# A change to a kernel

A Trainium2 kernel in raw Bass. Each change is traced through the code before it is run; then its result is given, and at the end why.

## The inputs

From the reference program:

~~~python
D_MODEL = 1024
BATCH = 1
SEQ = 256
DEPTH = 2
GRID_W = 64
HEAD_DIM = 64
ROPE_THETA = 10000.0
PLE_DIM = 256
NORM_EPS = 1e-6
NEG_INF = -1e30
Q_BLOCK = 128
A_HEADS = 4
A_Q_RANK = 256
A_KV_RANK = 128
A_NOPE = 64
A_ROPE = 32
A_V = 64
B_HEADS = 4
B_KV_HEADS = 2
C_PATTERNS = ((128, 1), (512, 4), (2048, 16))
C_HEADS_PER_GROUP = 4
C_BLOCK = 64
D_HEADS = 4
D_KV_HEADS = 2
D_HALF_WINDOW = 128
D_BLOCK = 128
N_BRANCHES = 4
BRANCH_WIDTH = 256
A_COLS = A_Q_RANK + A_KV_RANK + A_ROPE
B_COLS = (B_HEADS + 2 * B_KV_HEADS) * HEAD_DIM
C_COLS = len(C_PATTERNS) * 3 * C_HEADS_PER_GROUP * HEAD_DIM
D_COLS = (D_HEADS + 2 * D_KV_HEADS) * HEAD_DIM
GATE_COLS = N_BRANCHES * D_MODEL
IN_COLS = A_COLS + B_COLS + C_COLS + D_COLS + GATE_COLS
SPLIT_POINTS = (A_COLS, A_COLS + B_COLS, A_COLS + B_COLS + C_COLS, A_COLS + B_COLS + C_COLS + D_COLS)
D_FF = 4096
N_EXPERTS = 8
TOP_K = 2
MOE_FF = 3584
MOE_BLOCK = 128
N_DENSE = (DEPTH + 1) // 2
N_MOE = DEPTH // 2
def setup_inputs(seed: int = 0) -> dict:
    key = jax.random.key(seed)
    ks = iter(jax.random.split(key, 32))
    f32 = jnp.float32
    def w(shape, fan_in):
        return jax.random.normal(next(ks), shape, f32) * (fan_in ** -0.5)
    def gain(shape):
        return 1.0 + 0.05 * jax.random.normal(next(ks), shape, f32)
    return {
        "x": jax.random.normal(next(ks), (BATCH, SEQ, D_MODEL), f32),
        "p": jax.random.normal(next(ks), (DEPTH, BATCH, SEQ, PLE_DIM), f32),
        "w_in": w((DEPTH, D_MODEL, IN_COLS), D_MODEL),
        "a_qa_g": gain((DEPTH, A_Q_RANK)),
        "a_kva_g": gain((DEPTH, A_KV_RANK)),
        "a_w_uq": w((DEPTH, A_Q_RANK, A_HEADS * (A_NOPE + A_ROPE)), A_Q_RANK),
        "a_w_ukv": w((DEPTH, A_KV_RANK, A_HEADS * (A_NOPE + A_V)), A_KV_RANK),
        "b_q_g": gain((DEPTH, HEAD_DIM)),
        "b_k_g": gain((DEPTH, HEAD_DIM)),
        "d_sink": 0.5 * jax.random.normal(next(ks), (DEPTH, D_HEADS), f32),
        "w_branch": w((DEPTH, N_BRANCHES, BRANCH_WIDTH, D_MODEL), BRANCH_WIDTH),
        "w_out": w((DEPTH, D_MODEL, D_MODEL), D_MODEL),
        "mix_pre_g": gain((DEPTH, D_MODEL)),
        "mix_post_g": gain((DEPTH, D_MODEL)),
        "ffn_pre_g": gain((DEPTH, D_MODEL)),
        "ffn_post_g": gain((DEPTH, D_MODEL)),
        "ffn_w_gate": w((N_DENSE, D_MODEL, D_FF), D_MODEL),
        "ffn_w_up": w((N_DENSE, D_MODEL, D_FF), D_MODEL),
        "ffn_w_down": w((N_DENSE, D_FF, D_MODEL), D_FF),
        "router_w": w((N_MOE, D_MODEL, N_EXPERTS), D_MODEL),
        "router_b": 0.01 * jax.random.normal(next(ks), (N_MOE, N_EXPERTS), f32),
        "moe_w_gate": w((N_MOE, N_EXPERTS, D_MODEL, MOE_FF), D_MODEL),
        "moe_w_up": w((N_MOE, N_EXPERTS, D_MODEL, MOE_FF), D_MODEL),
        "moe_w_down": w((N_MOE, N_EXPERTS, MOE_FF, D_MODEL), MOE_FF),
        "ple_w_proj": w((DEPTH, PLE_DIM, D_MODEL), PLE_DIM),
        "ple_w_gate": w((DEPTH, D_MODEL, D_MODEL), D_MODEL),
        "ple_post_g": gain((DEPTH, D_MODEL)),
    }
def setup_inputs(seed=0):
    import zlib
    import numpy as np
    out = dict(_drawn_inputs(seed))
    spreads = {}
    factors = {'d_sink': 3.395, 'router_b': 8.0}
    for name, (base, spread) in spreads.items():
        noise = np.random.default_rng([zlib.crc32(name.encode()), seed]).standard_normal(out[name].shape)
        drawn = base * np.exp(spread * noise) if base else spread * noise
        out[name] = __import__('jax').numpy.asarray(drawn.astype(out[name].dtype))
    for name, factor in factors.items():
        out[name] = (out[name] * factor).astype(out[name].dtype)
    return out
~~~

## The kernel

This version passes the check below. Parts that the changes do not touch are left out, as marked.

~~~python
from contextlib import ExitStack
import numpy as np
import concourse.bass as bass
from concourse import mybir
ALU = mybir.AluOpType
ACT = mybir.ActivationFunctionType
AX = mybir.AxisListType
F32 = mybir.dt.float32
F32R = mybir.dt.float32r
I32 = mybir.dt.int32
P = 128
D_MODEL, SEQ, DEPTH = 1024, 256, 2
NT = SEQ // P
NK = D_MODEL // P
# ... lines 15 to 29 left out
RING = 6
SLOT = 2048
WORK = 26432
# ... lines 33 to 62 left out
        half = dim // 2
# ... lines 64 to 74 left out
WIDE_Z = [(B0, 512), (A0, B0 - A0), (D0, 512), (C0, 512)]
NARROW_Z = [(c, 256) for c in range(C0 + 512, D0, 256)]
def mixer_steps():
    zn = [("z", s) for s in NARROW_Z]
    steps = [("z", WIDE_Z[0]), ("norm_b",)] + [("z", s) for s in WIDE_Z[1:3]] + [("square_a",), ("z", WIDE_Z[3])]
# ... lines 80 to 86 left out
    for j, (b, h) in enumerate(heads):
# ... lines 88 to 103 left out
        if b == "C" and not last_of_branch:
            steps += [("more", j + 1) + heads[j + 1]]
        if item:
            steps += [("swap", item)]
        if last_of_branch and j + 1 < len(heads):
            steps += [("score", j + 1) + heads[j + 1]]
    steps += [("fill", u) for u in range(fill, 32)]
    return steps
# ... lines 112 to 127 left out
def pv_places():
    after = {}
    for n, s in enumerate(MIXER):
# ... lines 131 to 133 left out
        after[n] = n
        if follows[0] in ("swap", "more", "score"):
# ... lines 136 to 154 left out
def statistics():
# ... lines 156 to 162 left out
    return {k: n for n, k in enumerate(order)}
STAT = statistics()
def exchange_uses():
# ... lines 166 to 171 left out
    for layer in range(DEPTH):
# ... lines 173 to 192 left out
        if layer % 2:
            for t in range(NT):
# ... lines 195 to 197 left out
                if t == 0:
                    add(layer, "proj", 0, 0)
                    add(layer, "proj", 0, 1)
            add(layer, "rank")
        else:
            for t, half in ((0, 0), (0, 1), (1, 0), (1, 1)):
                add(layer, "proj", t, half)
    return {u: n for n, u in enumerate(uses)}, beside_units
def exchange_banks():
    last, bank_of, prior = {0: None, 1: None, 2: None}, [], []
    before_units = {}
    for (layer, *name), n in USE.items():
# ... lines 210 to 212 left out
        bank = UP if name == ["proj", 1, 1] else min(allowed, key=lambda b: -1 if last[b] is None else last[b])
# ... lines 214 to 225 left out
    def __init__(self, sem, at=0):
        self.sem, self.at = sem, at
# ... lines 228 to 236 left out
        return X_COUNT(DEPTH - 1, 1, 0) + 2 * t + half
    return X_COUNT(DEPTH - 1, 1, 0) + 2 * NT + (t and 1 + half)
HALF_SQUARES = {(0, "ple", 1): 0, (DEPTH - 1, "fpost", 0): 1, (DEPTH - 1, "ple", 1): 2}
HALVES = [slice(0, 512), slice(512, 1024)]
def PARAMS(layer):
    return 16 * (11 * (layer + 1) + 3)
def wait_from(eng, sem, value):
    if not isinstance(value, int) or value > 0:
        eng.wait_ge(sem, value)
# ... lines 246 to 251 stand in the diff
        self.down_done, self.first_tile_done = sem("ff_down_done"), sem("ff_down_first_tile_done")
class ExpertPass:
    def __init__(self, sem, tag, slots, loads0):
        self.slots, self.loads0 = slots, loads0
        self.first_row = 0 if tag == "moe" else N_EXPERTS
        self.up_gate_hi, self.up_gate_split = sem(f"{tag}_up_gate_hi_ready"), sem(f"{tag}_up_gate_split")
        self.up_gate_used = sem(f"{tag}_up_gate_used")
        self.down_hi, self.down_split = sem(f"{tag}_down_hi_ready"), sem(f"{tag}_down_split")
        self.silu_ready = sem(f"{tag}_silu_ready")
        self.hidden_ready, self.turned = sem(f"{tag}_hidden_ready"), sem(f"{tag}_hidden_turned")
# ... lines 262 to 278 left out
def ring_plan():
    plan, at, loops = {}, 0, {}
    for layer in range(DEPTH):
        for s in MIXER:
# ... lines 283 to 286 left out
            if s[0] == "fill" and s[1] % 8 == 0:
                b = BRANCH_ID[BRANCH_ORDER[s[1] // 8]]
                for i in range(4):
                    plan[at] = (layer, "gate", b, i)
# ... lines 291 to 305 left out
FF_BLOCKS = 2 * CW // P
# ... lines 307 to 310 left out
def trunk(nc, args):
# ... lines 312 to 316 left out
    with ctx:
# ... lines 318 to 325 left out
        def sem(name):
            return ctx.enter_context(nc.semaphore(name))
# ... lines 328 to 333 left out
        hT = sb("hT", [P, NK, SEQ])
        work_at = place[0]
        work = sb("work", [P, WORK])
        def rounded(name, at, shape):
            return nc.alloc_sbuf_tensor_at(name, shape, F32R, offset=work_at + 4 * at)
# ... lines 339 to 346 left out
        rtr_w = sb("rtr_w", [P, NK, 8])
# ... lines 348 to 364 left out
        def carve(start=0):
            at = [start]
            def take(n):
                at[0] += n
                assert at[0] <= WORK
                return work[:, at[0] - n:at[0]]
# ... lines 371 to 379 left out
        take(NK * SEQ)
        oT = take(NK * SEQ)
        post_tmp = oT.rearrange("p (t d) -> p t d", t=NT)
        oT = oT.rearrange("p (b s) -> p b s", b=NK)
# ... lines 384 to 392 left out
        zT_hi = nc.alloc_sbuf_tensor_at("zT_hi", [P, NK, SEQ], F32R, offset=hT_at)
        zT_lo = rounded("zT_lo", 13376, [P, NK, SEQ])
        z_hi_w = rounded("z_hi_w", 15424, [P, 2, SLOT])
        on_qa, on_heads, on_kc = [rounded(f"narrow_hi{at}", at, [P, NK, CW]) for at in (7488, 16448, 19520)]
        NARROW_HI = [on_qa, on_kc, on_heads, on_kc, on_heads, on_kc, on_heads]
        gate_hi_low = rounded("gate_hi_low", 12096, [P, 2, 512])[:, :, :]
        gate_hi_b = rounded("gate_hi_b", 0, [P, NT, GATE0])[:, :, B0:C0]
        late_gate_hi = rounded("late_gate_hi", 1024, [P, 3, 2, 512])
        up_gate_hi_w = rounded("up_gate_hi_w", 0, [P, 4, SLOT])
        ple_tmp = work[:, 2048:4096].rearrange("p (t d) -> p t d", t=NT)
        weight_hi_w = rounded("weight_hi_w", 5120, [P, 4, SLOT])
        junk = work[:, 4096:4096 + D_MODEL]
        down_hi_w = rounded("down_hi_w", 8192, [P, 2, SLOT])
        down_lo_w = rounded("down_lo_w", 12288, [P, 2, SLOT])
        hidden_hi = rounded("hidden_hi", 16384, [P, 4, SEQ])
        hidden_lo = rounded("hidden_lo", 17408, [P, 4, SEQ])
        first_gate_lo = nc.alloc_sbuf_tensor_at("first_gate_lo", [P, SLOT], F32R, offset=cn_at + 4 * CONST_AT["mask"])
        take = carve(18432)
        hidden = take(2 * SEQ)
        silu = take(4 * SEQ)
# ... lines 413 to 421 stand in the diff
        back_sb = work[:, 13312:17408].rearrange("p (t n d) -> p t n d", t=NT, n=2)
        take = carve(25088)
        p_sb = take(NT * PLE_DIM).rearrange("p (t c) -> p t c", t=NT)
        pleT = take(2 * SEQ).rearrange("p (k s) -> p k s", k=2)
        halved = hT[:, :, :].rearrange("p k s -> p (k s)").rearrange("p (t d) -> p t d", t=NT)
        halved_1 = work[:, 25088:26112]
        first_part = p_sb.rearrange("p t c -> p (t c)")
        second_part = work[:, 19456:19968]
        ple_hi_0 = rounded("ple_hi_0", 0, [P, SLOT])
        fsum, second_rows = xn, work[:, 23040:25088].rearrange("p (t d) -> p t d", t=NT)
        last_y_hi, last_y_lo = rounded("last_y_hi", 25088, [P, D_MODEL]), rounded("last_y_lo", 22016, [P, D_MODEL])
        last_spread = rounded("last_spread", 18432 + 6 * SEQ, [P, SEQ])
        proj_w = work[:, 13376:15424].rearrange("p (k c) -> p k c", k=2)
# ... lines 435 to 451 left out
        ps = ctx.enter_context(nc.psum_tensor("ps", [P, 8, 512], F32))
        O_BANK = ps[:, 3, 0:SEQ].rearrange("p (h s) -> p h s", h=2)
        def acc(t):
            return ps[:, 4 + 2 * t:6 + 2 * t, :]
        GATE_BANK, TURN_BANK, UP_BANK, SPREAD_BANK = (ps[:, b, :] for b in range(4))
        BACK = [ps[:, 2:4, :], ps[:, 6:8, :]]
        GATHER = [ps[:, 6, :], ps[:, 7, :]]
# ... lines 459 to 485 left out
        half_ple_done, half_gate, half_prod, half_rows = [sem(f"second_tile_first_half_{n}") for n in ("ple", "gate", "product", "rows")]
# ... lines 487 to 506 left out
        ffn = FeedForward(sem)
# ... lines 508 to 513 left out
        def expert_lo(run, b, j):
            if run is main_pass and isinstance(b, int) and (b, j) == (0, 0):
# ... lines 516 to 519 left out
        def turn_banks(layer, kind, t):
            return ps[:, 0:2, :] if (layer, kind, t) == (DEPTH - 1, "xt", 0) else acc(t)
        def product_parts(parts, weights):
            return list(enumerate(((parts[0], weights[0]), (parts[0], weights[1]), (parts[1], weights[0]))))
# ... lines 524 to 533 left out
        def stream_slot(layer, n):
# ... lines 535 to 537 left out
            return WHERE[(layer, "gate", BRANCH_ID[BRANCH_ORDER[order]], c // 2)], c % 2
        def stream_part(slot, n, pair):
            if n < len(NARROW_Z):
                return slot.rearrange("p (k c) -> p k c", k=NK)[:, :, pair]
# ... lines 542 to 552 left out
        def released(pos):
# ... lines 554 to 557 left out
            if kind == "gate":
# ... lines 559 to 567 left out
        def _(sp):
            w_in_v = [w_in[l].rearrange("(k p) c -> p k c", p=P) for l in range(DEPTH)]
            def load(pos, after_over=False):
# ... lines 571 to 594 left out
                if prior >= 0:
# ... lines 596 to 601 left out
                    elif kind == "ple":
                        n = r[0]
                        if n == 2:
                            sp.wait_ge(ffn.down_split, 2 * FF_BODIES - 1)
                        else:
                            sp.wait_ge(ffn.gu_ready, N_FFN_BLOCKS - (2 if n < 2 else 0))
# ... lines 608 to 613 left out
            def loop_ended(run):
                if run is ffn:
                    sp.wait_ge(ffn.gu_ready, N_FFN_BLOCKS)
                    sp.wait_ge(ffn.down_split, 2 * FF_BODIES)
# ... lines 618 to 620 left out
            def ffn_loads(body):
                for i in range(2):
                    for j in range(3):
# ... lines 624 to 628 left out
                        elif j < 2:
                            sp.wait_ge(ffn.gu_ready, (body - 1) * FF_BLOCKS + 2 * (i + 1))
                        else:
                            sp.wait_ge(ffn.down_split, (body - 1) * 2 + i + 1)
# ... lines 633 to 688 left out
            for layer in range(DEPTH):
# ... lines 690 to 703 left out
                else:
                    all_expert_loads(main_pass)
                    sp.wait_ge(overflow_ready, 1)
                    more = sp.value_load(overflow[0:1, 0:1], min_val=0, max_val=1)
# ... lines 708 to 722 left out
        def _(pool):
# ... lines 724 to 778 left out
            for layer in range(DEPTH):
# ... lines 780 to 809 left out
                if layer % 2:
# ... lines 811 to 824 left out
                    more = pool.value_load(overflow[0:1, 0:1], min_val=0, max_val=1)
# ... lines 826 to 841 left out
        def _(pe):
            mm = nc.tensor.matmul
# ... lines 844 to 848 left out
            def emptied(layer, *name):
                pe.wait_ge(ex_done, USE[(layer,) + name] + 1)
# ... lines 851 to 857 left out
            def wide_product(layer, bank, i, half, t):
# ... lines 859 to 861 left out
                hi, lo = [a.rearrange("p (k c) -> p k c", k=4) for a in (z_hi_w[:, half, :], ring_lo[:, pos % RING, :])]
                for k in range(4):
                    for n, (a, b) in product_parts((zT_hi, zT_lo), (hi, lo)):
                        m = mm(bank[:, 0:w], a[:, 4 * half + k, t * P:(t + 1) * P], b[:, k, 0:w],
# ... lines 866 to 882 left out
            def split_product(layer, kind, i, t, halves=range(2)):
                pos = WHERE[(layer, kind, i)]
                pe.wait_ge(weight_split, weight_number(layer, kind, i) + 1)
                hi, lo = [w.rearrange("p (k c) -> p k c", k=2) for w in (weight_place(layer, kind, i), ring_lo[:, pos % RING, :])]
                for k in range(2):
                    for n, (a, w) in enumerate(((hT_hi, hi), (hT_hi, lo), (hT_lo, hi))):
                        for half in halves:
                            m = mm(acc(t)[:, half, :], a[:, 2 * i + k, t * P:(t + 1) * P], w[:, k, half * 512:(half + 1) * 512],
                                   start=(i == k == n == 0), stop=(i == 3 and k == 1 and n == 2))
                return m
            def gate_part(layer, u, t):
# ... lines 894 to 896 left out
                hi, lo = gate_hi(u), stream_lo(layer, len(NARROW_Z) + u)
                for k in range(2):
                    for n, (a, w) in product_parts((zT_hi, zT_lo), (hi, lo)):
                        m = mm(ps[:, 6 + t, :], a[:, 2 * kp + k, t * P:(t + 1) * P], w[:, k, :],
                               start=(kp == k == n == 0), stop=(kp == GROUP - 1 and k == 1 and n == 2))
                return m
            def up_part(layer, group, t):
# ... lines 904 to 914 left out
                bank = ps[:, 3 if last else UP, :]
                for k in range(2):
                    m = mm(bank, oT[:, 2 * branch + k, t * P:(t + 1) * P], wb[:, k, blk * 512:(blk + 1) * 512],
# ... lines 918 to 926 left out
            def swap(layer, item):
# ... lines 928 to 943 left out
                for u, g in enumerate(groups):
                    bank = bank_for(layer, "swap", item, u)
                    for i, b in enumerate(g):
# ... lines 947 to 961 left out
            def score(layer, j, b, h, g):
                n = SETS * layer + SET0[j] + g
                wait_from(pe, score_read, n)
                for i in range(1 + g):
                    for t in range(NT):
                        q, k = score_operands(b, h, g + i, t)
                        to = ps[:, 4 + t, i * P:(i + 1) * P] if g else ps[:, 4 + t, 0:SEQ]
                        m = mm(to, q, k, start=True, stop=True)
# ... lines 970 to 976 left out
            def head_values(layer, j, b, h):
# ... lines 978 to 980 left out
                for g in range(NSETS[b]):
                    emptied(layer, "turn", j, g)
                    n = SETS * layer + SET0[j] + g
                    for i in range(2):
                        for t in range(NT):
                            v = values(b, h, 0, i) if g == 0 else values(b, h, 1 + i, t)
                            m = mm(O_BANK[t * HD:(t + 1) * HD, h % 2, :], v, pT[:, n % NPT, i, t * P:(t + 1) * P],
                                   start=(g == i == 0), stop=(g == NSETS[b] - 1 and i == 1))
                    m.then_inc(pv_done, 1)
# ... lines 990 to 1006 stand in the diff
                    if j in (0, 2):
                        pe.wait_ge(ffn.down_split, 2 * body + j // 2 + 1)
                    jj = j % 4
                    down_product(acc, tiles, jj, first, last).then_inc(done, 1)
                if more == "end":
                    gate_up(0)
                    down(-1)
                    for j in range(FF_BLOCKS - 1):
                        gate_up(j + 1)
                        down(j, tiles=(0,), done=ffn.first_tile_done)
                    down(FF_BLOCKS - 1, tiles=(0,), done=ffn.first_tile_done, last=True)
# ... lines 1018 to 1024 left out
                if more is not None:
                    down(-1)
                gate_up(1)
                down(0, first=more is None)
# ... lines 1029 to 1032 left out
            def down_product(to, tiles, j, first, last):
                hi, lo = [w[:, j // 2, :].rearrange("p (k c) -> p k c", k=2) for w in (down_hi_w, down_lo_w)]
                for t in tiles:
                    for n, (a, w) in enumerate(((hidden_hi, hi), (hidden_hi, lo), (hidden_lo, hi))):
                        for half in range(2):
                            m = mm(to(t)[:, half, :], a[:, j, t * P:(t + 1) * P],
                                   w[:, j % 2, half * 512:(half + 1) * 512], start=first and n == 0, stop=last and n == 2)
                return m
            def turn_tokens(run, e):
                pe.wait_ge(run.rows_in, 16 * (e if run is main_pass else e + 1))
# ... lines 1043 to 1047 left out
            def gather_first(run):
                pe.wait_ge(first_picked, 1)
                pe.wait_ge(xn_done, 2 * NT * DEPTH)
                for half in range(2):
                    for i in range(4):
                        c = (4 * half + i) * P
                        for t in range(NT):
                            m = mm(GATHER[half][:, i * P:(i + 1) * P], xn[:, t, c:c + P], pick[:, t, :],
                                   start=(t == 0), stop=(t == NT - 1))
                    m.then_inc(run.gathered, 1)
            def expert_turn(run, b):
                pe.wait_ge(run.hidden_ready, b + 1)
# ... lines 1060 to 1071 left out
            def expert_chunk(run):
                def chunk(b, e, c):
                    no_chunk_before = isinstance(b, int) and b == 0
                    no_expert_before = isinstance(e, int)
                    def product(bank, j):
# ... lines 1077 to 1080 left out
                        hi = up_gate_hi_w[:, j, :].rearrange("p (k c) -> p k c", k=4)
                        lo = expert_lo(run, b, j).rearrange("p (k c) -> p k c", k=4)
                        for k in range(4):
                            for n, (xs, w) in enumerate(((tokens_hi, hi), (tokens_hi, lo), (tokens_lo, hi))):
                                m = mm(bank, xs[:, 4 * half + k, :], w[:, k, :], start=(half == k == n == 0),
                                       stop=(half == 1 and k == 3 and n == 2))
                        m.then_inc(run.up_gate_used, 1)
                    wait_from(pe, run.silu_ready, b)
# ... lines 1089 to 1101 left out
                    wait_from(pe, run.hidden_ready, b)
# ... lines 1103 to 1105 left out
            def experts(run):
                if run is main_pass:
# ... lines 1108 to 1111 left out
            def last_down(run):
                last = ALL_CHUNKS - 1
                expert_turn(run, last)
                if run is main_pass:
# ... lines 1116 to 1118 left out
            def down_by_halves(run, b):
                pe.wait_ge(run.turned_split, b + 1)
                for half in range(2):
                    for j in range(E_BLOCKS):
                        if half == 0 and j % 2 == 0:
                            pe.wait_ge(run.down_split, 2 * b + j // 2 + 1)
                        hi, lo = [w[:, j // 2, :].rearrange("p (k c) -> p k c", k=2) for w in (down_hi_w, down_lo_w)]
                        for n, (a, w) in enumerate(((hidden_hi, hi), (hidden_hi, lo), (hidden_lo, hi))):
                            m = mm(acc(0)[:, half, :], a[:, j, 0:P], w[:, j % 2, half * 512:(half + 1) * 512],
# ... lines 1128 to 1134 left out
            def spread_last():
                pe.wait_ge(last_spread_ready, 1)
                for half in range(2):
                    pe.wait_ge(last_split, half + 1)
                    for t in range(NT):
                        for n, y in enumerate((last_y_hi, last_y_lo)):
                            m = mm(BACK[t][:, half, :], last_spread[:, t * P:(t + 1) * P], y[:, half * 512:(half + 1) * 512],
# ... lines 1142 to 1187 left out
            for layer in range(DEPTH):
                if layer == 0:
                    turn_split_tile(layer, "pre", xn, 0)
                for step_number, s in enumerate(MIXER):
                    if s[0] == "z":
                        c, w = s[1]
                        if s[1] in WIDE_Z:
                            i = WIDE_Z.index(s[1])
                            banks = [bank_for(layer, "z", c, t) for t in range(NT)]
                            if i == 0:
# ... lines 1198 to 1202 left out
                                wide_product(layer, banks[0], i, 1, 0).then_inc(ex_ready, 1)
# ... lines 1204 to 1214 left out
                        else:
# ... lines 1216 to 1218 left out
                            hi, lo = NARROW_HI[n], stream_lo(layer, n)
# ... lines 1220 to 1228 left out
                    elif s[0] == "project_a":
                        emptied(layer, "swap", "An", 1)
                        pe.wait_ge(params_in, PARAMS(layer))
                        for t in range(NT):
# ... lines 1233 to 1237 left out
                            mm(bank, lowT[:, 2, t * P:(t + 1) * P], w_ukv[:, :], start=True, stop=True).then_inc(ex_ready, 1)
# ... lines 1239 to 1330 left out
                else:
                    pe.wait_ge(routed, 1)
                    bank = bank_for(layer, "rank")
                    mm(bank[:, 0:8], upper, chosen[:, 0, :], start=True, stop=True)
                    mm(bank[:, 8:16], ones, chosen[:, 0, :], start=True, stop=False)
                    mm(bank[:, 8:16], upper, chosen[:, 1, :], start=False, stop=True)
                    mm(bank[:, 16:24], ones, chosen[:, 0, :], start=True, stop=False)
                    mm(bank[:, 16:24], ones, chosen[:, 1, :], start=False, stop=True).then_inc(ex_ready, 1)
                    experts(main_pass)
                    pe.wait_ge(overflow_ready, 1)
                    more = pe.value_load(overflow[0:1, 0:1], min_val=0, max_val=1)
                    with pe.If(more <= 0):
# ... lines 1343 to 1357 left out
        def _(act):
            copy, activation = nc.scalar.copy, nc.scalar.activation
            def taken(layer, *name):
                n = USE[(layer,) + name]
                act.wait_ge(ex_ready, n + 1)
                return ps[:, BANK_OF[n], :]
# ... lines 1364 to 1371 left out
            def turned_tile(layer, kind, t):
                for b in range(2):
                    bank = taken(layer, kind, t, b).rearrange("p (i s) -> p i s", i=4)
                    copy(hT[:, 4 * b:4 * b + 4, t * P:(t + 1) * P], bank).then_inc(ex_done, 1)
            def tile_his(layer, kind, t):
                to = zT_hi if kind == "pre" else hT_hi
                for b in range(2):
                    act.wait_ge(tile_turned, tile_number(layer, kind, t, b) + 1)
                    copy(to[:, 4 * b:4 * b + 4, t * P:(t + 1) * P], turn_banks(layer, kind, t)[:, b, :].rearrange("p (i s) -> p i s", i=4))\
# ... lines 1381 to 1386 left out
            def merged_his(layer, blk, t):
                bank = taken(layer, "merged", blk, t).rearrange("p (i s) -> p i s", i=4)
                activation(hT_hi[:, 4 * blk:4 * blk + 4, t * P:(t + 1) * P], bank, ACT.Copy, scale=0.5).then_inc(merged_hi, 1)
            def gate_tanh(layer, group, t):
# ... lines 1391 to 1397 left out
                activation(egate[:, t, :], ps[:, 6 + t, :], ACT.Tanh, scale=half_rstd[:, layer, t:t + 1]).then_inc(egate_done, 1)
# ... lines 1399 to 1402 left out
            def z_his(layer, i, half):
# ... lines 1404 to 1411 left out
                copy(wide(z_hi_w[:, half, :]), wide(slot_of(pos))).then_inc(z_hi, 1)
            def stream_his(layer, n):
# ... lines 1414 to 1427 left out
                if u < 0:
                    copy(NARROW_HI[n][:, :, :], stream_full(layer, n)).then_inc(stream_hi, 1)
                else:
                    copy(gate_hi(u), stream_full(layer, n)).then_inc(stream_hi, 1)
            def weight_his(layer, kind, i):
                pos = WHERE[(layer, kind, i)]
                loaded(act, pos)
                copy(weight_place(layer, kind, i), slot_of(pos)).then_inc(weight_hi, 1)
            def swapped(layer, item):
                if item in ("Aq", "Ak"):
                    for u in range(2):
                        bank = taken(layer, "swap", item, u)
                        dst = qaT if item == "Aq" else kaT
                        copy(dst[0:A_QK, 2 * u:2 * u + 2, :], bank[0:A_QK, :].rearrange("p (h s) -> p h s", h=2)).then_inc(ex_done, 1)
                elif item == "An":
                    for u, (a, n) in enumerate(((0, 2), (2, 1))):
                        bank = taken(layer, "swap", item, u)
                        copy(lowT[:, a:a + n, :], bank[:, 0:n * SEQ].rearrange("p (h s) -> p h s", h=n)).then_inc(ex_done, 1)
                elif item[-1] == "q":
                    to = qT if item[0] in "BD" else qcT[:, 2 * int(item[1]):2 * int(item[1]) + 2, :]
                    bank = taken(layer, "swap", item, 0)
                    copy(to[:, :, :], bank.rearrange("p (h s) -> p h s", h=2)).then_inc(ex_done, 1)
                else:
# ... lines 1451 to 1454 left out
                    ins = copy(to[:, a:a + n, :], keys)
                    if a == 0:
                        for half in range(2):
                            r, other = slice(half * HD, (half + 1) * HD), slice((1 - half) * HD, (2 - half) * HD)
                            ins = copy(to[r, n:2 * n, :], keys[other])
                    ins.then_inc(ex_done, 1)
            def up_gate_his(i, body):
                for n in range(2):
                    j = 3 * i + n
                    act.wait_ge(slot_in[ring_slot(j)], ((LOOPS[0] + j) // RING + 1 + body) * 16)
                    copy(up_gate_hi_w[:, 2 * i + n, :], ring[:, ring_slot(j), :]).then_inc(ffn.up_gate_hi, 1)
            def silus(body, last=False):
                block0 = body * FF_BLOCKS
                for j in range(FF_BLOCKS):
                    if j % 2 == 0:
                        n = 3 * (j // 2) + 2
                        act.wait_ge(slot_in[ring_slot(n)], ((LOOPS[0] + n) // RING + 1 + body) * 16)
# ... lines 1472 to 1479 stand in the diff
                        up_gate_his(0, body + 1)
            def expert_his(run, b, j):
                slot = expert_slot(j)
                act.wait_ge(run.slots[slot], (run.loads0[j] + 1 + b) * 16)
                if run is main_pass and isinstance(b, int) and (b, j) == (1, 0):
                    act.wait_ge(run.up_gate_used, 1)
                if j < 4:
                    copy(up_gate_hi_w[:, j, :], ring[:, slot, :]).then_inc(run.up_gate_hi, 1)
                else:
                    wait_from(act, run.down_done, 2 * (b - 1) + j - 3)
                    copy(down_hi_w[:, j - 4, :], ring[:, slot, :]).then_inc(run.down_hi, 1)
            def expert_silu(run, b):
                act.wait_ge(run.up_gate_used, 4 * b + 2)
                wait_from(act, run.hidden_ready, b)
                activation(e_silu, GATE_BANK, ACT.Silu).then_inc(run.silu_ready, 1)
            def turned_his(run, b):
                act.wait_ge(run.turned, b + 1)
                copy(hidden_hi[:, :, 0:CAP], TURN_BANK.rearrange("p (j n) -> p j n", j=E_BLOCKS)).then_inc(run.turned_hi, 1)
            def tokens(run, b, e, half, first):
# ... lines 1499 to 1501 left out
                copy(tokens_hi[:, 4 * half:4 * half + 4, :], GATHER[half].rearrange("p (k n) -> p k n", k=4)).then_inc(run.tokens_hi, 1)
            def fetch_rows(run, e):
                act.dma_start(token_rows, by_expert[run.first_row + e]).then_inc(run.rows_in, 16)
            def keep_result(run, e):
                act.wait_ge(run.down_done, 2 * (e + 1) * E_CHUNKS)
                copy(y_sb, acc(0).rearrange("p b c -> p (b c)")).then_inc(run.y_ready, 1)
                act.wait_ge(run.y_ready, e + 1)
                act.dma_start(by_expert[run.first_row + e], y_sb).then_inc(run.y_stored, 16)
            def expert_chunk(run):
                def chunk(b, e, c):
                    no_chunk_before = isinstance(b, int) and b == 0
                    no_expert_before = isinstance(e, int)
                    split_before = no_chunk_before and run is main_pass
# ... lines 1515 to 1521 left out
                    if c == 2:
                        if no_expert_before and run is main_pass:
# ... lines 1524 to 1528 left out
                    down_split_before = run is main_pass and isinstance(b, int) and b == 1
# ... lines 1530 to 1553 left out
            def last_result_his(half):
                act.wait_ge(main_pass.down_done, 2 * ALL_CHUNKS - 1 + half)
                copy(last_y_hi[:, half * 512:(half + 1) * 512], acc(0)[:, half, :]).then_inc(last_hi, 1)
# ... lines 1557 to 1598 left out
            def plain_turned(layer):
                copy(pleT, taken(layer, "pt").rearrange("p (k s) -> p k s", k=2)).then_inc(ex_done, 1)
            def plain_part(layer, to, t, half):
                activation(to[:, t, half * 512:(half + 1) * 512], taken(layer, "proj", t, half), ACT.Copy, scale=0.5)                    .then_inc(ex_done, 1)
            for layer in range(DEPTH):
# ... lines 1604 to 1612 left out
                for s in MIXER:
# ... lines 1614 to 1637 left out
                    elif s[0] == "project_a":
                        for t in range(NT):
# ... lines 1640 to 1642 left out
                            copy(qa_sb[:, t, :], bank[:, 0:384]).then_inc(ex_done, 1)
                            bank = taken(layer, "kva", t)
                            copy(kva[:, t, :], bank).then_inc(ex_done, 1)
# ... lines 1646 to 1656 left out
                    elif s[0] == "turn":
                        _, j, b, h = s
                        for g in range(NSETS[b]):
# ... lines 1660 to 1662 left out
                            copy(pT[:, n % NPT, :, :], bank.rearrange("p (k s) -> p k s", k=NT)).then_inc(ex_done, 1)
# ... lines 1664 to 1702 left out
                for t in range(NT):
# ... lines 1704 to 1710 left out
                    if t == 1 and layer % 2:
                        logits_out()
                        activation(first_part, taken(layer, "proj", 0, 0), ACT.Copy, scale=0.5).then_inc(ex_done, 1)
# ... lines 1714 to 1718 left out
                if layer % 2:
                    activation(second_part, taken(layer, "proj", 0, 1), ACT.Copy, scale=0.5).then_inc(ex_done, 1)
                turned_input(layer, 1)
                if layer % 2 == 0:
# ... lines 1723 to 1728 left out
                    act.wait_ge(ffn.first_tile_done, FF_BLOCKS)
# ... lines 1730 to 1732 left out
                    act.wait_ge(ffn.down_done, N_FFN_BLOCKS)
                    square((layer, "fpost", 1), acc(1).rearrange("p b c -> p (b c)"), junk)
                    copy(halved_1, halved[:, 1, :]).then_inc(second_half_moved, 1)
                else:
# ... lines 1737 to 1741 left out
                    copy(rank, bank[:, 0:24].rearrange("p (t e) -> p t e", t=3)).then_inc(ex_done, 1)
                    expert_his(main_pass, 0, 3)
                    act.wait_ge(ex_done, USE[(1, "proj", 0, 1)] + 1)
# ... lines 1745 to 1750 left out
                    more = act.value_load(overflow[0:1, 0:1], min_val=0, max_val=1)
                    with act.If(more <= 0):
# ... lines 1753 to 1756 left out
                        copy(last_spread[:, :], SPREAD_BANK[:, 0:SEQ]).then_inc(last_spread_ready, 1)
# ... lines 1758 to 1770 left out
                    with act.Else():
# ... lines 1772 to 1777 left out
                        copy(last_spread[:, :], SPREAD_BANK[:, 0:SEQ]).then_inc(last_spread_ready, 1)
# ... lines 1779 to 1800 left out
        def _(dve):
# ... lines 1802 to 1839 left out
            def tile_los(layer, kind, t):
                hi, lo = (zT_hi, zT_lo) if kind == "pre" else (hT_hi, hT_lo)
# ... lines 1842 to 1887 left out
            def rotate(src, dst, table, t, heads, groups):
# ... lines 1889 to 1900 left out
                if dst is None:
# ... lines 1902 to 1968 left out
            def softmax(layer, j, b, h):
# ... lines 1970 to 1974 left out
                for g in range(NSETS[b]):
                    k = SETS * layer + SET0[j] + g
                    dve.wait_ge(scored, k + 1)
                    for t in range(NT):
                        s = ps[:, 4 + t, 0:SEQ]
# ... lines 1980 to 1986 left out
                    if b == "C" and g == 0 and odd_unit_before(j, b) is not None:
# ... lines 1988 to 1998 left out
                if b != "C" and odd_unit_before(j, b) is not None:
# ... lines 2000 to 2008 left out
            def up_gate_los(i, body):
                for n in range(2):
                    slot = ring_slot(3 * i + n)
                    dve.wait_ge(ffn.up_gate_hi, 4 * body + 2 * i + n + 1)
                    v.tensor_tensor(ring_lo[:, slot, :], ring[:, slot, :], up_gate_hi_w[:, 2 * i + n, :], ALU.subtract)\
                        .then_inc(ffn.up_gate_split, 1)
            def hiddens(body, last=False):
                block0 = body * FF_BLOCKS
                for j in range(FF_BLOCKS):
                    if j % 2 == 0:
                        dve.wait_ge(ffn.down_hi, body * 2 + j // 2 + 1)
# ... lines 2020 to 2034 stand in the diff
                    if j == 2 and not last:
                        up_gate_los(0, body + 1)
            def expert_los(run, b, j):
                slot = expert_slot(j)
                if j < 4:
                    dve.wait_ge(run.up_gate_hi, 4 * b + j + 1)
                    v.tensor_tensor(expert_lo(run, b, j), ring[:, slot, :], up_gate_hi_w[:, j, :], ALU.subtract)\
                        .then_inc(run.up_gate_split, 1)
                else:
# ... lines 2044 to 2047 left out
            def expert_hidden(run, b):
                dve.wait_ge(run.silu_ready, b + 1)
                dve.wait_ge(run.up_gate_used, 4 * b + 4)
                wait_from(dve, run.turned, b)
                v.tensor_tensor(e_hidden, e_silu, UP_BANK, ALU.mult).then_inc(run.hidden_ready, 1)
            def turned_los(run, b):
                dve.wait_ge(run.turned_hi, b + 1)
                v.tensor_tensor(hidden_lo[:, :, 0:CAP], TURN_BANK.rearrange("p (j n) -> p j n", j=E_BLOCKS),
                                hidden_hi[:, :, 0:CAP], ALU.subtract).then_inc(run.turned_split, 1)
# ... lines 2057 to 2065 left out
            def find_rows():
# ... lines 2067 to 2069 left out
                for n, onehot in enumerate((first, second)):
# ... lines 2071 to 2073 left out
            def last_pick():
# ... lines 2075 to 2080 left out
                for n, onehot in enumerate((first, second)):
# ... lines 2082 to 2153 left out
            def last_ple_ends(layer):
                g = 5 * layer + 4
                dve.wait_ge(gain_in[g % 2], 16 * (g // 2 + 1))
                for t, halves in ((0, (slice(0, D_MODEL),)), (1, HALVES)):
                    for i, part in enumerate(halves):
# ... lines 2159 to 2170 left out
            def expert_chunk(run):
                def chunk(b, e, c):
                    no_chunk_before = isinstance(b, int) and b == 0
                    no_expert_before = isinstance(e, int)
                    split_before = no_chunk_before and run is main_pass
# ... lines 2176 to 2254 left out
            for layer in range(DEPTH):
# ... lines 2256 to 2321 left out
                for t in range(NT):
                    dve.wait_ge(mix_done, NT * layer + t + 1)
                    if t == 1 and layer % 2 == 0:
                        n = USE[(layer, "pt")]
                        dve.wait_ge(ex_ready, n + 1)
                        v.tensor_copy(pleT, ps[:, BANK_OF[n], :].rearrange("p (k s) -> p k s", k=2)).then_inc(ex_done, 1)
                    residual(layer, "post", 1, t, flat(t), post_tmp[:, t, :])
                    if t == 1 and layer % 2 == 0:
# ... lines 2330 to 2332 left out
                        v.tensor_scalar(halved[:, 0, 0:512], ps[:, BANK_OF[n], :], 0.5, None, ALU.mult).then_inc(ex_done, 1)
# ... lines 2334 to 2337 left out
                if layer % 2 == 0:
                    tile_los(layer, "fpre", 1)
                    dve.wait_ge(ex_ready, USE[(layer, "proj", 1, 1)] + 1)
# ... lines 2341 to 2345 left out
                    dve.wait_ge(ffn.first_tile_done, FF_BLOCKS)
# ... lines 2347 to 2349 left out
                    dve.wait_ge(ffn.down_done, N_FFN_BLOCKS)
                    residual(layer, "fpost", 3, 1, flat(1), post_tmp[:, 1, :])
                else:
# ... lines 2353 to 2356 left out
                    more = dve.value_load(overflow[0:1, 0:1], min_val=0, max_val=1)
                    steps = step.at
# ... lines 2359 to 2434 left out
~~~

## The check

Each version is built for the chip and then run in the instruction-level simulator with its race detector on. The run must end, and the outputs must be finite and agree with the reference within bounds. A version can fail by a data race, a semaphore race, a deadlock, NaN or inf, wrong values, a read of memory that it has not written, or a refusal by the build. The simulator fills memory that was never written with NaN and refuses most reads of bytes that still belong to an earlier tile. The race detector takes semaphore waits and drains, with what follows from them, as order. Queue order serves between TensorE's matmuls and transposes, except in the row-tile case below; on another engine it does not order a compute instruction's write after an earlier compute instruction's read, whatever the distance. It also counts as data races, when nothing orders them, two engines on one PSUM bank and 32-partition quadrant, reads included; two matmuls from different row tiles of one tiling mode into one bank and quadrant; and two Pool instructions in which different Q7 cores both read or both write the same 16 partitions, the cores being counted from each operand's start partition. A wait on an engine's compute instruction covers its earlier compute instructions. Most reads of SBUF or PSUM bytes last written under another tensor's name are refused, padding included.

## Change 1, to the kernel above

~~~diff
--- before.py
+++ after.py
@@ -246,6 +246,7 @@
 class FeedForward:
     def __init__(self, sem):
         self.gu_ready, self.silu_ready = sem("ff_gate_up_ready"), sem("ff_silu_ready")
+        self.low_copied, self.gate_summed = sem("ff_low_part_copied"), sem("ff_gate_parts_summed")
         self.hidden_step, self.hidden_ready = sem("ff_hidden_step"), sem("ff_hidden_ready")
         self.up_gate_hi, self.up_gate_split = sem("ff_up_gate_hi_ready"), sem("ff_up_gate_split")
         self.down_hi, self.down_split = sem("ff_down_hi_ready"), sem("ff_down_split")
@@ -413,9 +414,10 @@
         e_hidden, e_silu = hidden[:, 0:ECW], silu[:, 0:ECW]
         hidden = hidden.rearrange("p (n s) -> p n s", n=2)
         silu = silu.rearrange("p (n s) -> p n s", n=4)
+        gate_up_sum = work[:, 18432:18432 + 4 * SEQ].rearrange("p (n i s) -> p n i s", n=2, i=2)
         small_at = 18432 + 7 * SEQ
-        hT_hi = rounded("hT_hi", 20992, [P, NK, SEQ])
-        hT_lo = rounded("hT_lo", 23040, [P, NK, SEQ])
+        hT_both = rounded("hT_both", 20992, [P, 2, NK, SEQ])
+        hT_hi, hT_lo = hT_both[:, 0, :, :], hT_both[:, 1, :, :]
         tokens_hi = rounded("tokens_hi", 20992, [P, NK, CAP])
         tokens_lo = rounded("tokens_lo", 22016, [P, NK, CAP])
         y_sb, token_rows = work[:, 23040:24064], work[:, 24064:25088]
@@ -990,17 +992,23 @@
             def feed_forward(body, more=None):
                 block0 = body * FF_BLOCKS
                 def gate_up(j):
-                    wait_from(pe, ffn.hidden_ready, block0 + j - 3)
+                    wait_from(pe, ffn.hidden_ready, block0 + j - 1)
+                    if j == 1 and more is None:
+                        for half in range(2):
+                            emptied(0, "proj", 1, half)
                     if j % 2 == 0:
                         pe.wait_ge(ffn.up_gate_split, body * 4 + j + 2)
                     cols = slice((j % 2) * P, (j % 2 + 1) * P)
                     for i in range(2):
                         hi = up_gate_hi_w[:, 2 * (j // 2) + i, :].rearrange("p (k c) -> p k c", k=NK)
                         lo = ring_lo[:, ring_slot(3 * (j // 2) + i), :].rearrange("p (k c) -> p k c", k=NK)
+                        both = ps[:, 2 * (j % 2) + i, :].rearrange("p (n s) -> p n s", n=2)
                         for k in range(NK):
-                            for n, (w, xs) in enumerate(((hi, hT_hi), (hi, hT_lo), (lo, hT_hi))):
-                                m = mm(ps[:, j, i * SEQ:(i + 1) * SEQ], w[:, k, cols], xs[:, k, :],
-                                       start=(k == 0 and n == 0), stop=(k == NK - 1 and n == 2))
+                            if k == NK - 1:
+                                mm(both[:, 0, :], lo[:, k, cols], hT_hi[:, k, :], start=False, stop=False)
+                            m = mm(both, hi[:, k, cols], hT_both[:, :, k, :], start=(k == 0), stop=(k == NK - 1))
+                            if k < NK - 1:
+                                mm(both[:, 0, :], lo[:, k, cols], hT_hi[:, k, :], start=False, stop=False)
                     m.then_inc(ffn.gu_ready, 1)
                 def down(j, first=False, last=False, tiles=range(NT), done=ffn.down_done):
                     pe.wait_ge(ffn.hidden_ready, block0 + j + 1)
@@ -1472,8 +1480,12 @@
                         wait_from(act, ffn.down_done, block0 + j - 2)
                         copy(down_hi_w[:, j // 2, :], ring[:, ring_slot(n), :]).then_inc(ffn.down_hi, 1)
                     act.wait_ge(ffn.gu_ready, block0 + j + 1)
-                    wait_from(act, ffn.hidden_ready, block0 + j - 3)
-                    activation(silu[:, j, :], ps[:, j, SEQ:2 * SEQ], ACT.Silu).then_inc(ffn.silu_ready, 1)
+                    wait_from(act, ffn.hidden_ready, block0 + j - 1)
+                    banks = 2 * (j % 2)
+                    copy(gate_up_sum[:, j % 2, :, :], ps[:, banks:banks + 2, SEQ:2 * SEQ]).then_inc(ffn.low_copied, 1)
+                    gate = gate_up_sum[:, j % 2, 1, :]
+                    act.wait_ge(ffn.gate_summed, block0 + j + 1)
+                    activation(gate, gate, ACT.Silu).then_inc(ffn.silu_ready, 1)
                     if j == 0:
                         up_gate_his(1, body)
                     if j == 2 and not last:
@@ -2020,15 +2032,19 @@
                         wait_from(dve, ffn.down_done, block0 + j - 2)
                         v.tensor_tensor(down_lo_w[:, j // 2, :], ring[:, ring_slot(3 * (j // 2) + 2), :], down_hi_w[:, j // 2, :],
                                         ALU.subtract).then_inc(ffn.down_split, 1)
-                    h, hi, lo = hidden[:, j % 2, :], hidden_hi[:, j, :], hidden_lo[:, j, :]
+                    h, gate = gate_up_sum[:, j % 2, 0, :], gate_up_sum[:, j % 2, 1, :]
+                    hi, lo = hidden_hi[:, j, :], hidden_lo[:, j, :]
+                    banks, steps = 2 * (j % 2), block0 * 3 + 3 * j
+                    dve.wait_ge(ffn.low_copied, block0 + j + 1)
+                    v.tensor_tensor(gate, ps[:, banks + 1, 0:SEQ], gate, ALU.add).then_inc(ffn.gate_summed, 1)
+                    v.tensor_tensor(h, ps[:, banks, 0:SEQ], h, ALU.add).then_inc(ffn.hidden_step, 1)
                     dve.wait_ge(ffn.silu_ready, block0 + j + 1)
+                    dve.wait_ge(ffn.hidden_step, steps + 1)
+                    v.tensor_tensor(h, gate, h, ALU.mult).then_inc(ffn.hidden_step, 1)
                     wait_from(dve, ffn.down_done, block0 + j - 3)
-                    wait_from(dve, ffn.hidden_ready, block0 + j)
-                    v.tensor_tensor(h, silu[:, j, :], ps[:, j, 0:SEQ], ALU.mult).then_inc(ffn.hidden_step, 1)
-                    steps = block0 * 2 + 2 * j
-                    dve.wait_ge(ffn.hidden_step, steps + 1)
+                    dve.wait_ge(ffn.hidden_step, steps + 2)
                     v.tensor_copy(hi, h).then_inc(ffn.hidden_step, 1)
-                    dve.wait_ge(ffn.hidden_step, steps + 2)
+                    dve.wait_ge(ffn.hidden_step, steps + 3)
                     v.tensor_tensor(lo, h, hi, ALU.subtract).then_inc(ffn.hidden_ready, 1)
                     if j == 0:
                         up_gate_los(1, body)
~~~

### Trace

1. The diff, hunk by hunk.
 - `FeedForward`: new semaphores `low_copied` and `gate_summed`.
 - Layout: new view `gate_up_sum` = `work` 18432 to 19456 as [P, 2, 2, 256]. `hT_both` at 20992, [P, 2, 8, 256], replaces two tensors; `hT_hi` and `hT_lo` become its views.
 - PE `gate_up`: the `hidden_ready` lag goes from 4 blocks to 2; new `emptied` waits at j = 1 of the first body; banks `2 * (j % 2) + i`; one 512-column product replaces two of 256.
 - ACT `silus`: a copy of the upper bank halves, a wait on `gate_summed`, then Silu in place.
 - DVE `hiddens`: two adds and a multiply; three `hidden_step` increments a block instead of two; a moved `down_done` wait; a removed `hidden_ready` wait.

2. Does the layout keep its bytes? `hT_both` spans 2·8·256 = 4096 words, 20992 to 25088. The old pair covered 20992 to 23040 and 23040 to 25088, so the places are identical and no space is added. The printed writers `tile_his` and `merged_his` slice `hT_hi` with three indices, which fits the views. Both write and read now go under the name `hT_both`. The PE reads in `split_product` and `gate_up` use the same views. `gate_up_sum` lies inside old `hidden` (18432 to 18944) plus the first half of `silu` (18944 to 19456), under the name `work`. This closes.

3. Is the new product legal and is its arithmetic right? `both` is [P, 2, 256] = 512 fp32 = 2048 bytes, exactly one bank, which the Trainium skill's PSUM page allows for one matmul. The moving operand `hT_both[:, :, k, :]` takes partitions from dim 0, then steps 2048 words for n and 1 for s; 512 columns is the stated maximum. Half 0 receives hi·x_hi and lo·x_hi, half 1 receives hi·x_lo. The sum of the halves is the old three-term sum.

4. Do the flags keep the partial sums? Trip k = 0: `start=(k == 0)` clears and writes all 512 columns, then the lo product with `start=False` adds onto half 0. Trip k = 3: both add. Trip k = 7: the lo product goes first, then the wide one with `stop=True`. By the PSUM page a matmul without `first_mm` adds where the bit is set, and k = 0 set every column. Bank i = 1 is a separate bank, so its start clears nothing of i = 0. Every element is written and the wide stop comes last.

5. Are banks reused too soon? j = 0 uses 0 and 1, j = 1 uses 2 and 3, j = 2 uses 0 and 1 again. `gate_up(2)` waits `hidden_ready >= block0 + 1`, that is block 0 finished. That increment is DVE's last for the block, behind both PSUM adds, and those waited on `low_copied`, so ACT's read is covered too. j = 0 of body 1 waits for 4 - 1 = 3, old block 2, the last user of banks 0 and 1. j = 3 waits for block0 + 2, hence block 1. This closes.

6. Can ACT and DVE meet on one bank? Within block j, DVE's first add follows `dve.wait_ge(ffn.low_copied, block0 + j + 1)`, so ACT's copy is complete. ACT may copy j + 1 while DVE adds j, but j + 1 has the other bank pair. ACT's copy of j + 2 needs `gu_ready` of j + 2, which itself needs `hidden_ready` of j. No shared bank is left open.

7. First body: what was in the banks? Old `gate_up(0)` wrote bank 0 and `gate_up(1)` bank 1; now `gate_up(0)` writes 0 and 1, and `gate_up(1)` writes 2 and 3. `exchange_banks` puts `["proj", 1, 1]` in UP = 2. Formerly bank 2 was first written at j = 2, behind `down(0)` and so behind ACT's evacuation. Now j = 1 needs an own wait, and `for half in range(2): emptied(0, "proj", 1, half)` supplies it. Bank 3 held attention outputs and the last `up_part`. Their products reach the merged values and residual that `hT_both` is built from, so consumption seems to precede.

8. Could `proj` (1, 0) be in bank 1, now written one block earlier? Its bank is the `min(allowed, ...)` choice, and `allowed`, the ACT lines 1723 to 1728 and the PE lines 1018 to 1024 are left out. The old order had to protect a bank 0 or bank 1 occupant from `gate_up(0)` or `gate_up(1)`, with no wait printed between these for that purpose. `gate_up(0)` does wait on `up_gate_split >= 2`, fed by ACT copies and DVE subtractions, but their place against the evacuation is not printed. The point stays an open risk, with nothing printed that shows a fault.

9. Can the new `emptied` waits hang or be met by a wrong increment? The two numbers are `USE + 1` for the last two exchange uses of layer 0. DVE's wait for `proj` (1, 1) stands before its `first_tile_done` wait, and nothing printed makes either evacuation need `gate_up(1)`. The (1, 1) count is the total so far and needs every evacuation. Whether the increments of (1, 0) and (1, 1) are ordered on `ex_done` rests on left-out lines.

10. `gate_up_sum` slots. ACT's copy at j = 2 overwrites slot 0, after `wait_from(act, ffn.hidden_ready, block0 + 1)`. The final reader of h, `v.tensor_tensor(lo, h, hi, ...)`, carries that increment, and the multiply that read `gate` came earlier on DVE. The removed `wait_from(dve, ffn.hidden_ready, block0 + j)` ordered reuse of h on DVE; that order now passes through ACT's wait and `low_copied`. In the first body, ACT's copy into 18432 follows `gu_ready`, which follows DVE's splitting of the normalised rows and so the residual before it. This closes.

11. Same-engine hazards on DVE. The gate add writes `gate`; ACT waits `gate_summed`, reads and rewrites it, then increments `silu_ready`. DVE waits for that and also `hidden_step >= steps + 1` for the h add. With block0 = 0: j = 0 gives steps 0, increments to 1, 2, 3 and waits 1, 2, 3. j = 2 gives steps 6, waits 7, 8, 9. Body 1, j = 0: steps 12 after four blocks of three. The last block of body b ends at 12b + 12. Every RAW pair has a wait. ACT's copy and in-place Silu are ordered through `gate_summed`.

12. Operand rules. Each add has one PSUM and one SBUF input, the multiply has two SBUF inputs starting at partition 0. No instruction takes two PSUM tensors. i = 0 is up and i = 1 is gate, as before; DVE reads `banks + 1` for gate and `banks` for up, matching the copy's order in `gate_up_sum`.

13. `hidden_hi` reuse: `wait_from(dve, ffn.down_done, block0 + j - 3)` still precedes the copy to `hi`. At body 1, j = 0 it waits for 1, the completion of `down` for block 0, the old reader of slot 0. The multiply now goes ahead of it but writes only h.

14. Cycle check: `gate_up(j + 1)` needs hidden j - 1, while PE has already issued `down(j - 1)`, which needed the same. ACT's copy j needs `gu_ready` j; DVE's adds need the copy; Silu needs the gate add; the multiply needs Silu. `up_gate_his(1, body)` follows Silu at j = 0 and `up_gate_los(1, body)` follows hidden 0, before `gate_up(2)` needs them. In the "end" body `gate_up(3)` needs block 1 only. No cycle appears.

15. Weighing: sums, flags, counters and reuse distances all close. The riskiest new access is `gate_up(1)` writing bank 2 in the first body, closed by `emptied(0, "proj", 1, half)`. The remainder is the earlier use of bank 1 by `gate_up(0)`, where the deciding lines are left out; a failure there would be a data race. The forecast is a pass.

Verdict before the run: it passes the check (chance of passing: 80 in 100).

### Result

The version passed the check. It also gave the right result on a Trainium2 chip.

## Why change 1 passed

A near version read memory that it had not written, or went out of bounds:

~~~text
RuntimeError: Attempt to read data for sbuf tensor hT_both_99 (id: 56) accessed memory that's potentially conflicting with
  - hT_hi_97 (line 339, 
~~~

From that version to this one:

~~~diff
--- before.py
+++ after.py
@@ -417,7 +417,6 @@
         gate_up_sum = work[:, 18432:18432 + 4 * SEQ].rearrange("p (n i s) -> p n i s", n=2, i=2)
         small_at = 18432 + 7 * SEQ
-        hT_hi = rounded("hT_hi", 20992, [P, NK, SEQ])
-        hT_lo = rounded("hT_lo", 23040, [P, NK, SEQ])
         hT_both = rounded("hT_both", 20992, [P, 2, NK, SEQ])
+        hT_hi, hT_lo = hT_both[:, 0, :, :], hT_both[:, 1, :, :]
         tokens_hi = rounded("tokens_hi", 20992, [P, NK, CAP])
         tokens_lo = rounded("tokens_lo", 22016, [P, NK, CAP])
@@ -995,4 +994,7 @@
                 def gate_up(j):
                     wait_from(pe, ffn.hidden_ready, block0 + j - 1)
+                    if j == 1 and more is None:
+                        for half in range(2):
+                            emptied(0, "proj", 1, half)
                     if j % 2 == 0:
                         pe.wait_ge(ffn.up_gate_split, body * 4 + j + 2)
~~~

The case rests on the check's stated rule that most reads of bytes last written under another tensor's name are refused. `gate_up` now reads both parts through one operand, `hT_both[:, :, k, :]`, so both parts must be written under that name. The passing version allocates `hT_both` at 20992 and makes `hT_hi, hT_lo = hT_both[:, 0, :, :], hT_both[:, 1, :, :]`. Writers such as `tile_his` and `merged_his` therefore write `hT_both` itself. Its 2·8·256 = 4096 words end at 25088, where the old pair ended.

The near version kept `hT_hi = rounded("hT_hi", ...)` and `hT_lo = rounded("hT_lo", ...)` beside `hT_both` on the same bytes. The message names exactly that pair: a read of `hT_both_99` conflicting with `hT_hi_97`. The offsets agreed; the name did not.

The sum also holds. By the Trainium skill's PSUM page, a matmul without `first_mm` adds where the bit is set. The k = 0 wide product sets it on all 512 columns of its bank, and the lo products then add to half 0. The earlier write of bank 2 is guarded by `emptied(0, "proj", 1, half)`; no run of a version that lacks only that wait is shown.

The trace in hindsight. The forecast was right. Step 2 decided it: it found the views at the old places and that "Both write and read now go under the name `hT_both`", which is the point on which the near version failed. Steps 3 to 6 and 11 to 13 rest on printed lines. Step 7 on bank 3 ("seems to precede"), step 8 on bank 1, step 9 on the order of the `ex_done` increments and step 10 on the earlier users of the scratch words rested partly on left-out lines. The pass settles those doubts for the check; the chip run gave the right result but does not show each ordering.

To carry over. When one operand is widened to span two adjacent tensors, check that every writer reaches those bytes under the new tensor's name, as views of it, and not through separate allocations at the same offsets.
